# A change to a kernel

A Trainium2 kernel in raw Bass. Each change is traced through the code before it is run; then its result is given, and at the end why.

## The inputs

From the reference program:

~~~python
D_MODEL = 1024
BATCH = 1
SEQ = 512
DEPTH = 1
DEC_BATCH = 8
DEC_SEQ = 16
PAST_LEN = 128
CHUNK = 64
D_CONV = D_MODEL
CONV_W = 3
RET_HEADS = 4
RET_DK = D_MODEL // RET_HEADS
RET_DV = D_MODEL // RET_HEADS
D_RET_V = RET_HEADS * RET_DV
D_MIX = D_MODEL
ROPE_BASE = 10000.0
PEER_HEADS = 8
N_KEYS = 128
N_EXPERTS = N_KEYS * N_KEYS
PEER_TOPK = 16
D_KEY = 256
D_HALF = D_KEY // 2
PEER_BLOCK = 128
EPS = 1e-6
IN_SPLITS = (D_CONV, D_CONV, D_CONV, RET_HEADS * RET_DK, RET_HEADS * RET_DK, D_RET_V, D_RET_V, D_MIX, D_MIX)
D_IN = 3 * D_CONV + 2 * RET_HEADS * RET_DK + 2 * D_RET_V + 2 * D_MIX
kernel_name = 'hybrid_conv_retention_peer_stream_step'
_drawn_inputs = setup_inputs
def setup_inputs(seed: int = 0) -> dict:
    key = jax.random.key(seed)
    ks = jax.random.split(key, 15)
    nrm = jax.random.normal
    f32 = jnp.float32
    return {
        'x_prompt': nrm(ks[0], (BATCH, SEQ, D_MODEL), f32),
        'x_sample': nrm(ks[1], (DEC_BATCH, DEC_SEQ, D_MODEL), f32),
        'state_conv': nrm(ks[2], (DEPTH, DEC_BATCH, CONV_W - 1, D_CONV), f32),
        'state_ret': nrm(ks[3], (DEPTH, DEC_BATCH, RET_HEADS, RET_DK, RET_DV), f32) * RET_DK ** -0.5,
        'norm1_g': 1.0 + 0.02 * nrm(ks[4], (DEPTH, D_MODEL), f32),
        'w_in': nrm(ks[5], (DEPTH, D_MODEL, D_IN), f32) * D_MODEL ** -0.5,
        'conv_w': nrm(ks[6], (DEPTH, CONV_W, D_CONV), f32) * CONV_W ** -0.5,
        'w_out': nrm(ks[7], (DEPTH, D_MIX, D_MODEL), f32) * D_MIX ** -0.5,
        'norm2_g': 1.0 + 0.02 * nrm(ks[8], (DEPTH, D_MODEL), f32),
        'peer_wq': nrm(ks[9], (DEPTH, D_MODEL, PEER_HEADS * D_KEY), f32) * D_MODEL ** -0.5,
        'peer_subkeys': nrm(ks[10], (DEPTH, 2, N_KEYS, D_HALF), f32) * D_HALF ** -0.5,
        'peer_u': nrm(ks[11], (DEPTH, N_EXPERTS, D_MODEL), f32) * D_MODEL ** -0.5,
        'peer_v': nrm(ks[12], (DEPTH, N_EXPERTS, D_MODEL), f32) * PEER_HEADS ** -0.5,
        'final_g': 1.0 + 0.02 * nrm(ks[13], (D_MODEL,), f32),
    }
def setup_inputs(seed=0):
    import zlib
    import numpy as np
    out = dict(_drawn_inputs(seed))
    spreads = {}
    factors = {}
    for name, (base, spread) in spreads.items():
        noise = np.random.default_rng([zlib.crc32(name.encode()), seed]).standard_normal(out[name].shape)
        drawn = base * np.exp(spread * noise) if base else spread * noise
        out[name] = __import__('jax').numpy.asarray(drawn.astype(out[name].dtype))
    for name, factor in factors.items():
        out[name] = (out[name] * factor).astype(out[name].dtype)
    return out
~~~

## The kernel

This version passes the check below. Parts that the changes do not touch are left out, as marked.

~~~python
from contextlib import ExitStack
import numpy as np
import concourse.bass as bass
from concourse import mybir
from concourse.alu_op_type import AluOpType as ALU
F32 = mybir.dt.float32
F32R = mybir.dt.float32r
BF16 = mybir.dt.bfloat16
U32 = mybir.dt.uint32
ACT = mybir.ActivationFunctionType
AX = mybir.AxisListType
ds = bass.ds
P = 128
D = 1024
KT = D // P
PROMPT, STREAMS, STEP = 512, 8, 16
T = PROMPT + STREAMS * STEP
TT = T // P
PT = PROMPT // P
HALF = T // 2
PAST = 128
CONV_W = 3
HEADS, DK, DV = 4, 256, 256
PH, NKEY, TOPK = 8, 128, 16
SIDES = 2 * PH
KW = 6
GROUP = 4
# ... lines 28 to 30 left out
A_MIX = 9 * KT
# ... lines 32 to 37 left out
LOWEST = -3.0e38
NS = 2
ND = TT - NS
SD = NS * P
TD = T - SD
NB = TD // GT
ROWS = NS * P
PAIR = 2
NPAIR = ROWS // PAIR
SLOTS = 14
UP_BANKS = 2
EXP_AT = (10, 23, 48, 74, 99)
SCORES_AT = {1: 11, 2: 24, 3: 58, 4: 84}
# ... lines 51 to 56 stand in the diff
NPAIR_U = 4 * GAP
def rows_order():
    order = [("u", r) for r in range(PAIR)]
# ... lines 60 to 105 left out
class Line:
    def __init__(self, eng, sem):
        self.eng, self.sem, self.base, self.n = eng, sem, 0, 0
    def turn(self, i, per):
        self.start, self.per = self.base + self.n, per
        self.base, self.n = self.start + i * per, 0
    def close(self, turns):
        assert self.n == self.per, (self.n, self.per)
        self.base, self.n = self.start + turns * self.per, 0
# ... lines 115 to 117 left out
    def then(self, ins):
        self.mark(ins)
        self.eng.wait_ge(self.sem, self.base + self.n)
# ... lines 121 to 127 stand in the diff
            return nc.alloc_sbuf_tensor_at(f"b{names[0]}", shape, dt, offset=off)
        def take(cursor, shape, dt):
            n = int(np.prod(shape[1:])) * (2 if dt == BF16 else 4)
            n = (n + 31) // 32 * 32
            t = at(cursor[0], shape, dt)
# ... lines 133 to 135 left out
        def sem(name):
            return ctx.enter_context(nc.semaphore(name))
        base = [(nc.sbuf_base + 63) // 64 * 64]
        h_from = base[0]
        h_hi = take(base, [P, KT, T], F32R)
        h_lo = take(base, [P, KT, T], F32R)
        x = take(base, [P, TT, D], F32)
        raw = take(base, [P, GROUP, D], F32)
        wa_from = base[0]
        wa_hi = [take(base, [P, D], F32R) for _ in range(GROUP)]
# ... lines 146 to 151 stand in the diff
        rms = take(base, [P, TT], F32)
        rstd = take(base, [P, TT], F32)
        eps = take(base, [P, 1], F32)
        nothing = take(base, [P, 1], F32)
        after = base[0]
        r = [after]
        yret = take(r, [P, KT, T], F32)
# ... lines 159 to 193 left out
        wb = [top - 8 * D * 4]
        assert c[0] <= wb[0]
        wb_hi, wb_lo = [], []
        for u in range(GROUP):
            wb_hi.append(take(wb, [P, D], F32R))
            wb_lo.append(take(wb, [P, D], F32R))
# ... lines 200 to 206 stand in the diff
        k1T = take(k, [P, TD], F32)
        k2T = take(k, [P, TD], F32)
        wT = take(k, [P, TD], F32)
        iotaK = take(k, [P, NKEY], F32)
        iota16 = take(k, [P, TOPK], F32)
        skT = take(k, [P, 2, NKEY], F32)
        row_id = take(k, [P, NS, PH * TOPK], U32)
        row_g = take(k, [P, NS, PH * TOPK], F32)
# ... lines 215 to 247 left out
        ps = ctx.enter_context(nc.psum_tensor("ps", [P, 8, 512], F32))
        gates = nc.dram_tensor("gates", [NB, P, NKEY, GT], F32).ap()
        acts = nc.dram_tensor("acts", [NKEY, P, TD], F32).ap()
# ... lines 251 to 258 left out
        peer_consts = sem("retrieval_consts_loaded")
        x_loaded = [sem(f"x_loaded{i}") for i in range(TT)]
# ... lines 261 to 264 left out
        xs_ready = sem("xs_ready")
# ... lines 266 to 307 left out
        gt_stored = [sem(f"gt_stored{i}") for i in range(2)]
        g_loaded = [sem(f"g_loaded{v}") for v in range(2)]
        al_loaded = [sem(f"al_loaded{v}") for v in range(2)]
# ... lines 311 to 316 stand in the diff
        row_done = sem("row_added")
        y_ready = sem("y_ready")
        y_stored = [sem(f"y_stored{i}") for i in range(2)]
        fin_loaded = sem("fin_loaded")
        N_W0 = A_MIX
        N_WQ = N_W0 + N_WOUT
        A_U = A_MIX + A_WQ
        A_V = A_U + NKEY
# ... lines 325 to 328 left out
        def _(sp):
            def tile_in(u, src, turn_, first=False):
                if not first:
                    sp.wait_ge(lo_ready, turn_ * GROUP + (u + 1 - GROUP))
# ... lines 333 to 338 stand in the diff
                tile_in(u, io["w_in"][u, :, :], 0, first=True)
            for t, n in ((cos, "cos"), (sin, "sin"), (g16, "g16"), (ones, "ones"), (g2, "norm2_g")):
                sp.dma_start(t[:, :], io[n]).then_inc(ret_consts, 16)
            sp.dma_start(kcol[:, :, :].rearrange("p a b -> p (a b)"), io["kcol"]).then_inc(ret_consts, 16)
            for u in range(GROUP):
                tile_in(u, io["w_in"][GROUP + u, :, :], 1)
            def state_of(name, h, s):
                return io[name][ds(h, 1), :, s, :, :].rearrange("o p a b -> (o p) a b")
            def states_out(g, which):
                for s in which:
                    sp.wait_ge(st_ready, g * (1 + STREAMS) + (s + 1))
                    if s == 0:
                        sp.dma_start(io["sp_out"][ds(g, 1), :, :, :].rearrange("o p a b -> (o p) (a b)"),
                                     sp_new[:, :]).then_inc(sp_stored, 16)
                    else:
                        sp.dma_start(state_of("ss_out", g, s - 1), s_in[:, s - 1, :, :]).then_inc(st_stored[s - 1], 16)
            STATES = {4: range(3), 5: range(3, 6), 6: range(6, 9)}
# ... lines 356 to 361 stand in the diff
                        for dst, n, w in ((dec, "dec", PROMPT), (dec_s, "dec_s", P), (gq, "gq", P)):
                            sp.dma_start(dst[:, :], io[n][:, ds(h * w - w, w)]).then_inc(tabs_loaded, 16)
                    if not first:
                        states_out(h - 2, STATES.get(t, ()))
                    if t == 7:
                        for s in range(STREAMS):
                            if not first:
                                sp.wait_ge(st_stored[s], h * 16 - 16)
                            sp.dma_start(s_in[:, s, :, :], state_of("s_in", h - 1, s)).then_inc(s_loaded[s], 16)
            head_in(1, True)
            with sp.Fori(2, HEADS + 1) as h:
                head_in(h, False)
# ... lines 374 to 386 stand in the diff
                else:
                    sp.wait_ge(a_used, A_MIX + i - 3)
                sp.dma_start(raw[:, i % GROUP, :], src).then_inc(loaded[i % GROUP], 16)
            def acts_out(e):
                sp.wait_ge(evac, A_U + e + 1)
                sp.dma_start(tile_of(acts, e), spill[:, e % 2, :]).then_inc(a_stored[e % 2], 16)
# ... lines 393 to 401 left out
            for i in range(2):
                sp.wait_ge(gt_stored[i], 16 * (NB // 2))
                sp.wait_ge(a_stored[i], 16 * (NKEY // 2))
            def group_in(g):
                if g >= 2:
                    sp.wait_ge(p_ready, (g - 1) * GROUP)
                src = gates[:, :, g * GROUP:(g + 1) * GROUP, :].rearrange("b p k t -> p b (k t)")
                sp.dma_start(gr[:, g % 2, :, :, :].rearrange("p b k t -> p b (k t)"), src).then_inc(g_loaded[g % 2], 16)
                src = acts[g * GROUP:(g + 1) * GROUP, :, :].rearrange("k p t -> p k t")
                sp.dma_start(al[:, g % 2, :, :], src).then_inc(al_loaded[g % 2], 16)
# ... lines 412 to 419 left out
            sp.wait_ge(row_done, ROWS)
            sp.dma_start(fin_g[:, :], io["final_g"]).then_inc(fin_loaded, 16)
            for tt in range(TT):
                sp.wait_ge(y_ready, tt + 1)
                sp.dma_start(io["y"][tt * P:(tt + 1) * P, :], fin_y[:, tt % 2, :]).then_inc(y_stored[tt % 2], 16)
            sp.wait_ge(y_stored[0], 16 * ((TT + 1) // 2))
            sp.wait_ge(y_stored[1], 16 * (TT // 2))
        @block.gpsimd
        def _(pool):
# ... lines 429 to 452 left out
                low(A, u, N_W0 + GROUP + u)
            for n, (kind, r_) in enumerate(ORDER):
# ... lines 455 to 466 stand in the diff
        def _(act):
            def high_a(u, n, a, ring_free=True):
# ... lines 469 to 479 left out
            def out_of_psum(dst, par, func, a):
                act.wait_ge(a_used, a + 1)
                nc.scalar.activation(two(dst), tile_psum(par), func).then_inc(evac, 1)
            def norm_row(which, tt):
# ... lines 484 to 488 left out
                nc.scalar.activation(rms[:, tt:tt + 1], ss[:, tt:tt + 1], ACT.Sqrt, bias=eps[:, 0:1],
                                     scale=1.0 / D).then_inc(rms_ready, 1)
            def scale_rows(which, tt, xs_):
# ... lines 492 to 494 left out
                nc.scalar.activation(xs_[:, tt % 2, :], x[:, tt, :], ACT.Copy,
                                     scale=rstd[:, tt:tt + 1]).then_inc(xs_ready, 1)
            act.dma_start(ident[:, :], io["ident"]).then_inc(consts, 16)
            act.dma_start(g1[:, :], io["norm1_g"]).then_inc(consts, 16)
            act.wait_ge(eps_ready, 1)
            for tt in range(TT):
                act.wait_ge(x_loaded[tt], 16)
# ... lines 502 to 507 left out
            def retention_step(g, t):
                if t in (1, 2):
                    for tt in range(4) if t == 1 else [4]:
                        act.wait_ge(kvT_done, g * TT + (tt + 1))
                        nc.scalar.activation(kv[:, tt, :], ps[:, 4 + tt % 4, :], ACT.Copy).then_inc(kv_ready, 1)
                if t == 4:
                    for et in range(2):
                        act.wait_ge(o_done, g * 2 + (et + 1))
                        nc.scalar.activation(o_sb[:, et, 0:PROMPT], ps[:, 6 - 2 * et, :], ACT.Copy).then_inc(o_ready, 1)
                if t == 7:
                    act.wait_ge(cross_done, g * STREAMS + STREAMS)
                    for et in range(2):
                        nc.scalar.activation(o_sb[:, et, PROMPT:T], ps[:, 7 - 2 * et, 0:P], ACT.Copy).then_inc(o_ready, 1)
# ... lines 521 to 523 left out
            def retention_end(g):
                act.wait_ge(st_ready, g * 9 + 9)
                act.wait_ge(ms_done, g + 1)
                nc.scalar.activation(two(sq[0]), ps[:, 5:8:2, 0:HALF], ACT.Sqrt, bias=eps[:, 0:1]).then_inc(orms_ready, 1)
            def head_tile(h, t, first=False, second=False):
# ... lines 529 to 536 left out
                if t < 4:
                    dst = qk_raw[:, t, :]
# ... lines 539 to 542 left out
                elif t < 6:
                    dst = vT[:, t - 4, :]
                else:
                    dst = yret[:, ds(h * 2 + (t - 6), 1), :].rearrange("p o t -> p (o t)")
                out_of_psum(dst, t % 2, ACT.Silu if t >= 6 else ACT.Copy, h * 8 + t)
            def gb_tile(t):
                a = HEADS * 8 + t
                high_a((t + 2) % GROUP, a + 2, a + 2)
                if t == 0:
                    retention_end(HEADS - 2)
                    act.wait_ge(qk_ready, 2 * HEADS)
# ... lines 554 to 567 left out
            def conv_tile(ct, u, first=False):
                if u == 0 and not first:
                    act.wait_ge(c_used, ct)
                out_of_psum(c_in[:, u, :], u % 2, ACT.Sigmoid if u == 3 else ACT.Copy, ct * GROUP + (HEADS * 8 + KT + u))
            def conv_tiles(ct, first=False):
                for u in range(GROUP):
                    a = ct * GROUP + (HEADS * 8 + KT + u)
                    high_a((u + 2) % GROUP, a + 2, a + 2)
                    if first and u == 0:
                        act.wait_ge(gate_used, KT)
                        act.dma_start(convw[:, :, :].rearrange("p a b -> p (a b)"), io["conv_w"]).then_inc(conv_consts, 16)
                        act.dma_start(sconv[:, :, :].rearrange("p a b -> p (a b)"), io["state_conv"]).then_inc(conv_consts, 16)
# ... lines 580 to 586 left out
            for s in [sp_stored] + st_stored:
                act.wait_ge(s, 16 * HEADS)
# ... lines 589 to 600 left out
            act.dma_start(io["newc"], newc[:, :, :].rearrange("p a b -> p (a b)")).then_inc(out_stored, 16)
            for tt in range(TT):
                act.wait_ge(acc_added, 2 * (tt + 1))
                norm_row(1, tt)
                if tt < TT - 1:
                    scale_rows(1, tt, xs2)
# ... lines 607 to 613 stand in the diff
            for s in range(SIDES):
                out_of_psum(qpT[:, s, :], s % 2, ACT.Copy, A_MIX + s)
            def up_evac(e):
# ... lines 617 to 619 left out
                nc.scalar.activation(spill[:, e % 2, :], ps[:, 2 + e % UP_BANKS, 0:TD], ACT.Gelu).then_inc(evac, 1)
# ... lines 621 to 626 left out
            def gate_out(n):
# ... lines 628 to 634 left out
                src = ps[:, 4 + n % 4, :].rearrange("p (t k) -> p k t", t=4)
                at_ = (n % 8) * 4
                nc.scalar.activation(gts[blk_ % 2][:, :, at_:at_ + 4], src, ACT.Copy).then_inc(gt_ready, 1)
# ... lines 638 to 656 left out
            for tt in range(TT):
                if tt < NS:
                    act.wait_ge(row_done, (tt + 1) * P)
                else:
                    act.wait_ge(acc_added, 10 + 2 * (tt - NS + 1))
                norm_row(2, tt)
        @block.vector
        def _(dve):
            line = Line(dve, dve_chain)
            def then(ins, s, value):
                ins.then_inc(s, 1)
                dve.wait_ge(s, value)
# ... lines 669 to 678 left out
            def split_rows(which, tt, hf_, gain):
                for b in range(2):
# ... lines 681 to 684 left out
                    src = ps[:, b, :].rearrange("p (k t) -> p k t", k=4)
# ... lines 686 to 699 left out
            def rotate(h, src, dst, n):
                a, b = qk_raw[:, src, :], qk_raw[:, src + 1, :]
                line.then(nc.vector.tensor_tensor(dst[:, 0, :], a, cos[:, :], ALU.mult))
                line.then(nc.vector.tensor_tensor(dst[:, 1, :], a, sin[:, :], ALU.mult))
                line.then(nc.vector.tensor_tensor(a, b, sin[:, :], ALU.mult))
# ... lines 705 to 717 stand in the diff
                    bank, n = [5, 6, 7, 4, 5][j], att_n[j]
# ... lines 719 to 724 stand in the diff
                for s in range(KW - PT):
                    stream_keys(g, s)
# ... lines 727 to 732 stand in the diff
                then(nc.vector.tensor_scalar(kw[:, (PT + s) % KW, :], kv[:, PT, 0:DK], key_decay(g, PT + s), None,
                                             ALU.mult), kw_ready, g * 12 + (PT + s + 1))
            def prompt_state(g, first):
                dve.wait_ge(st_done, g * 9 + 1)
                if not first:
                    dve.wait_ge(sp_stored, g * 16)
                then(nc.vector.tensor_copy(sp_new[:, :], ps[:, 6, :]), st_ready, g * 9 + 1)
# ... lines 740 to 748 left out
            def outputs(g):
# ... lines 750 to 758 left out
                for et in range(2):
                    yr = yret[:, ds(g * 2 + et, 1), :].rearrange("p o t -> p (o t)")
                    line.then(nc.vector.tensor_tensor(o_sb[:, et, :], o_sb[:, et, :], r_, ALU.mult))
                    then(nc.vector.tensor_tensor(yr, yr, o_sb[:, et, :], ALU.mult), yret_ready, g * 2 + (et + 1))
            def gb_times(t):
                dve.wait_ge(evac, HEADS * 8 + t + 1)
# ... lines 765 to 781 stand in the diff
            line.close(1)
            with dve.Fori(2, HEADS) as h:
# ... lines 784 to 802 stand in the diff
            uv = ub[:, 2 + PROMPT:UB].rearrange("p (b s) -> p b s", b=STREAMS)
            C_PER = 2 + 1 + 3 + 1 + 3 + 1
# ... lines 805 to 812 stand in the diff
                line.then(nc.vector.tensor_tensor(uv[:, :, 2:], streams_of(cc[:, PROMPT:T]), streams_of(ch[:, PROMPT:T]), ALU.mult))
                line.then(nc.vector.tensor_copy(uv[:, :, 0:2], sconv[:, ds(ct, 1), :].rearrange("p o (b s) -> p (o b) s", b=STREAMS)))
                w = [convw[:, ds(ct, 1), i:i + 1].rearrange("p o t -> p (o t)") for i in range(CONV_W)]
# ... lines 816 to 843 stand in the diff
                        between[n // 2]()
            def norm_step(tt):
                if tt < TT:
                    row_factor(1, tt)
                if tt:
# ... lines 849 to 859 stand in the diff
                every = list(enumerate(zip(rows, less)))
                settle()
                for s, (row, _) in every:
                    last = nc.vector.max(values[:, s, 0:8], row)
                line.then(last)
                settle()
                for s, (row, low) in every:
                    last = nc.vector.match_replace(low, values[:, s, 0:8], row, LOWEST)
                line.then(last)
                settle()
                for s, (row, low) in every:
                    nc.vector.max(values[:, s, 8:16], low)
                    last = nc.vector.max_index(places[:, s, 0:8], values[:, s, 0:8], row)
                line.then(last)
                settle()
                for s, (_, low) in every:
                    last = nc.vector.max_index(places[:, s, 8:16], values[:, s, 8:16], low)
# ... lines 877 to 921 left out
            def picks_out(tt):
# ... lines 923 to 927 left out
                nc.vector.tensor_copy(wT[:, tok], ps[:, 4, 2 * P:3 * P]).then_inc(pickT_used, 1)
                dve.wait_ge(pickT_used, i + 1)
            acc = ps[:, 0:2, :].rearrange("p a b -> p (a b)")
            def dot(r_):
                n = PLACE["u", r_]
                dve.wait_ge(row_in[n % SLOTS], 16 * (n // SLOTS + 1))
# ... lines 934 to 936 left out
            def pair_step(b):
                for i in range(PAIR):
# ... lines 939 to 947 left out
                    dve.wait_ge(row_in[n % SLOTS], 16 * (n // SLOTS + 1))
# ... lines 949 to 982 left out
            for tt in range(NS, TT):
                first = (tt - NS) * GAP
# ... lines 985 to 1021 left out
        def _(pe):
            def product(u, par, n, a, wait_evac=True, rows_from=None):
# ... lines 1024 to 1026 left out
                for hv in range(2):
# ... lines 1028 to 1032 left out
                    for k in range(KT):
# ... lines 1034 to 1036 left out
                        last = nc.tensor.matmul(out, wa_lo[u][:, cols], h_hi[:, k, tok], start=False, stop=(k == KT - 1))
                last.then_inc(a_used, 1)
            def by_token(lhs, rhs, stage, odd, ready, first=False, between=()):
                between = list(between)
                for n in range(10):
                    tt, dh = n // 2, n % 2
# ... lines 1043 to 1047 left out
                    for i, ((lh, ll), (rh, rl)) in enumerate(zip(lhs, rhs)):
# ... lines 1049 to 1053 left out
                        last = nc.tensor.matmul(out, lh[:, tok], rl[:, cols], start=False, stop=e_)
# ... lines 1055 to 1057 left out
            def turn_rows(which, tt, xs_):
                pe.wait_ge(xs_ready, which * TT + tt + 1)
                for b in range(2):
                    if tt:
                        pe.wait_ge(h_ready if which else h_split, which * 2 * TT + 2 * (tt - 1) + b + 1)
                    for k in range(4):
                        cols = slice((4 * b + k) * P, (4 * b + k + 1) * P)
                        last = nc.tensor.transpose(ps[:, b, k * P:(k + 1) * P], xs_[:, tt % 2, cols], ident[:, :])
# ... lines 1066 to 1071 left out
            def turn_kv(tt):
                for i, src in enumerate((kT[:, 0, :], kT[:, 1, :], vT[:, 0, :], vT[:, 1, :])):
                    last = nc.tensor.transpose(ps[:, 4 + tt % 4, i * P:(i + 1) * P], src[:, tt * P:(tt + 1) * P], ident[:, :])
                last.then_inc(kvT_done, 1)
            def score(j):
                n, bank, q0 = att_n[j], [5, 6, 7, 4, 5][j], j * P
                for d in range(2):
                    last = nc.tensor.matmul(ps[:, bank, 0:n], kT[:, d, q0:q0 + P], qT[:, d, q0:q0 + n],
                                            start=(d == 0), stop=(d == 1))
                last.then_inc(att_done, 1)
            def stream(g, s):
                pe.wait_ge(s_loaded[s], g * 16 + 16)
                for et in range(2):
                    for d in range(2):
                        last = nc.tensor.matmul(
# ... lines 1087 to 1093 left out
                for d in range(2):
                    last = nc.tensor.matmul(ps[:, bank, d * DV:(d + 1) * DV], kw[:, (PT + s) % KW, d * P:(d + 1) * P],
                                            kv[:, PT, DK:DK + DV], start=True, stop=True)
                last.then_inc(st_done, 1)
            def retention_step(g, t, first=False):
# ... lines 1099 to 1117 left out
                if t == 3:
                    pe.wait_ge(att_ready, g * 5 + 5)
                    for et in range(2):
                        cols = slice(DK + et * P, DK + (et + 1) * P)
                        for j in range(PT):
                            last = nc.tensor.matmul(ps[:, 6 - 2 * et, j * P:PROMPT], kv[:, j, cols],
                                                    att[:, att_at[j]:att_at[j] + att_n[j]], start=(j == 0), stop=(j == PT - 1))
                        last.then_inc(o_done, 1)
                if t == 4:
                    pe.wait_ge(o_ready, g * 4 + 2)
                    pe.wait_ge(kw_ready, g * 12 + PT)
                    for d in range(2):
                        for j in range(PT):
                            last = nc.tensor.matmul(ps[:, 6, d * DV:(d + 1) * DV], kw[:, j, d * P:(d + 1) * P],
                                                    kv[:, j, DK:DK + DV], start=(j == 0), stop=(j == PT - 1))
                    last.then_inc(st_done, 1)
# ... lines 1134 to 1140 left out
                if t == 7:
                    pe.wait_ge(sq_ready, g * 2 + 2)
                    for hv in range(2):
                        for et in range(2):
                            last = nc.tensor.matmul(ps[:, 5 + 2 * hv, 0:HALF], ones[:, :],
                                                    sq[et][:, hv * HALF:(hv + 1) * HALF], start=(et == 0), stop=(et == 1))
                    last.then_inc(ms_done, 1)
# ... lines 1148 to 1170 left out
            pe.wait_ge(evac, A_MIX)
            pe.wait_ge(yret_ready, 2 * HEADS)
            by_token([(m_hi[:, kk, :], m_lo[:, kk, :]) for kk in range(KT)], wb + wa, 0, 0, w_out_ready, first=True,
                     between=[lambda tt=tt: norm_step(tt) for tt in range(TT)])
            norm_step(TT)
            def plain_tile(i):
                n = N_WQ + i
# ... lines 1178 to 1183 stand in the diff
                    pe.wait_ge(evac, A_MIX + s - 1)
                for hv in range(2):
                    for k in range(KT):
# ... lines 1187 to 1193 stand in the diff
                    pe.wait_ge(s_used, tt)
                if tt > NS:
                    pe.wait_ge(pickT_used, tt - NS)
                for s in range(SIDES):
                    last = nc.tensor.matmul(ps[:, 4 + s // 4, (s % 4) * NKEY:(s % 4 + 1) * NKEY],
                                            qpT[:, s, tt * P:(tt + 1) * P], skT[:, s % 2, :], start=True, stop=True)
                last.then_inc(s_done, 1)
            def picks_turned(tt):
                pe.wait_ge(pick_ready, tt - NS + 1)
                for i in range(3):
                    last = nc.tensor.transpose(ps[:, 4, i * P:(i + 1) * P], pick[:, i, :], ident[:, :])
                last.then_inc(pickT_done, 1)
            def up(e):
# ... lines 1207 to 1209 left out
                for k in range(KT):
                    last = nc.tensor.matmul(ps[:, 2 + e % UP_BANKS, 0:TD], w[:, k * P:(k + 1) * P], h2[:, k, SD:T],
                                            start=(k == 0), stop=(k == KT - 1))
                last.then_inc(a_used, 1)
            def scatter(blk_):
                par = blk_ % 2
                pe.wait_ge(onehot_ready, blk_ + 1)
                for q in range(2):
# ... lines 1218 to 1222 left out
                    for w in range(4):
                        b = q * 4 + w
                        last = nc.tensor.matmul(ps[:, 4 + n % 4, w * NKEY:(w + 1) * NKEY], eq2[:, par, b, :],
                                                ew[:, par, b, :], start=True, stop=True)
                    last.then_inc(onehot_used, 1)
# ... lines 1228 to 1240 left out
            for e in range(NKEY):
                w = plain_tile(A_WQ + NKEY + e)
                pe.wait_ge(p_ready, e + 1)
                for i in range(ND):
                    for dh in range(2):
                        last = nc.tensor.matmul(ps[:, 2 + 2 * i + dh, :], p32[:, e % GROUP, i * P:(i + 1) * P],
                                                w[:, dh * 512:(dh + 1) * 512], start=(e == 0), stop=(e == NKEY - 1))
                last.then_inc(a_used, 1)
# ... lines 1249 to 1252 left out
def kernel(x_prompt, x_sample, state_conv, state_ret, norm1_g, w_in, conv_w, w_out, norm2_g,
# ... lines 1254 to 1259 left out
    x = np.concatenate([np.asarray(x_prompt).reshape(-1, D), np.asarray(x_sample).reshape(-1, D)])
    arrays = {
        "x": x,
        "w_in": column_tiles(w_in[0])[w_in_order()],
        "w_out": np.asarray(w_out[0]).reshape(KT, P, D),
        "wq": column_tiles(peer_wq[0]),
        "u_t": np.asarray(peer_u[0]).reshape(NKEY, P, KT, P).transpose(0, 3, 2, 1).reshape(NKEY, P, D),
# ... lines 1267 to 1274 stand in the diff
        "s_in": np.asarray(state_ret[0]).reshape(STREAMS, HEADS, 2, P, DV).transpose(1, 3, 0, 2, 4),
        "skT": np.asarray(peer_subkeys[0]).transpose(2, 0, 1).reshape(P, -1),
    }
    arrays.update(tables())
    arrays = {k: np.ascontiguousarray(v) for k, v in arrays.items()}
    nc = bacc.Bacc("TRN2", target_bir_lowering=False, num_devices=1)
    io, named = {}, {}
    for name, a in arrays.items():
        named["in_" + name] = a
        io[name] = nc.dram_tensor("in_" + name, a.shape, mybir.dt.from_np(a.dtype), kind="ExternalInput").ap()
    for name, shape in OUTS.items():
        io[name] = nc.dram_tensor("out_" + name, shape, F32, kind="ExternalOutput").ap()
# ... lines 1287 to 1290 left out
    sp = got["out_sp_out"].transpose(0, 2, 1, 3).reshape(1, 1, HEADS, DK, DV)
# ... lines 1292 to 1294 left out
~~~

## The check

Each version is built for the chip and then run in the instruction-level simulator with its race detector on. The run must end, and the outputs must be finite and agree with the reference within bounds. A version can fail by a data race, a semaphore race, a deadlock, NaN or inf, wrong values, a read of memory that it has not written, or a refusal by the build. The simulator fills memory that was never written with NaN and refuses most reads of bytes that still belong to an earlier tile.

## Change 1, to the kernel above

~~~diff
--- before.py
+++ after.py
@@ -51,6 +51,12 @@
 PICKT_AT = {2: 51, 3: 77, 4: 102}
 GATE_AT = 104
 GAP = 12
+TURN_IN = (3, 3, 2, 3, 2, 2, 2, 1)
+PER_HEAD = sum(TURN_IN)
+PER_CONV = 6
+TURNED_GB = 2 + PER_HEAD
+TURNED_CONV = HEADS * PER_HEAD + TURNED_GB
+N_CONV = (NKEY - TURNED_CONV) // PER_CONV
 def pair_at(b):
     gap = b // GAP
     return (25, 51, 77)[gap] + b % GAP if gap < 3 else GATE_AT + 2 * (b - 3 * GAP)
@@ -121,7 +127,8 @@
 def build_program(nc, io):
     ctx = ExitStack()
     with ctx:
-        io["v_rows"] = io["peer_v"].rearrange("e p d -> (e p) d")
+        v_rows = io["peer_v"].rearrange("e p d -> (e p) d")
+        u_rows = nc.dram_tensor("u_rows", [NKEY * P, D], F32).ap()
         names = [0]
         def at(off, shape, dt):
             names[0] += 1
@@ -146,6 +153,8 @@
         wa_lo = [take(base, [P, D], F32R) for _ in range(GROUP)]
         ident = take(base, [P, P], F32)
         ones = take(base, [P, P], F32)
+        u_in = [x[:, i, :] for i in range(3)]
+        u_turned = [x[:, 3 + i, :] for i in range(2)]
         g1 = take(base, [P, KT], F32)
         g2 = take(base, [P, KT], F32)
         ss = take(base, [P, TT], F32)
@@ -200,7 +209,6 @@
         h2 = at(h_from, [P, KT, T], F32)
         xs2 = at(h_from + KT * T * 4, [P, 2, D], F32)
         h_row = at(h_from + KT * T * 4 + 8192, [P, NS, D], F32)
-        g_row = at(h_from + KT * T * 4 + 16384, [P, D], F32)
         slot_from = [wa_from + i * 8192 for i in range(4)] + [top - 16384, top - 8192, h_from + KT * T * 4]
         slots = [at(o_ + 4 * D * half, [P, D], F32) for o_ in slot_from for half in range(2)]
         k = [after]
@@ -311,6 +319,11 @@
         a_stored = [sem(f"a_stored{i}") for i in range(2)]
         p_ready = sem("p_ready")
         rows_ready = sem("row_numbers_ready")
+        u_loaded = [sem(f"u_tile_loaded{i}") for i in range(3)]
+        turned = sem("u_tile_turned")
+        u_stored = [sem(f"u_rows_stored{i}") for i in range(2)]
+        hrow_done = sem("h_rows_done")
+        hrow_ready = sem("h_rows_ready")
         row_in = [sem(f"row_loaded{i}") for i in range(SLOTS)]
         dot_one = sem("row_dot_done")
         act_done = sem("row_gelu_done")
@@ -333,6 +346,19 @@
                 sp.dma_start(raw[:, u, :], src).then_inc(loaded[u], 16)
             def tile_of(t, i):
                 return t[ds(i, 1), :, :].rearrange("o p f -> (o p) f")
+            u_rows_of = u_rows.rearrange("(e n i) (b f) -> e b i n f", e=NKEY, n=4, b=4)
+            def turn_out(m, r=0, per=0):
+                sp.wait_ge(turned, r * per + (m + 1))
+                src = u_turned[m % 2].rearrange("p (n f) -> p n f", n=4)
+                for b in range(4):
+                    dst = u_rows_of[ds(r * per + m, 1), b, :, :, :].rearrange("o i n f -> (o i) n f")
+                    sp.dma_start(dst, src[32 * b:32 * b + 32, :, :]).then_inc(u_stored[m % 2], 16)
+            def turn_in(m, r=0, per=0, first=False):
+                if not first:
+                    sp.wait_ge(turned, r * per + (m - 2))
+                sp.dma_start(u_in[m % 3], tile_of(io["u_t"], r * per + m)).then_inc(u_loaded[m % 3], 16)
+                if not first:
+                    turn_out(m - 3, r, per)
             for tt in range(TT):
                 sp.dma_start(x[:, tt, :], io["x"][tt * P:(tt + 1) * P, :]).then_inc(x_loaded[tt], 16)
             for u in range(GROUP):
@@ -356,6 +382,11 @@
             def head_in(h, first, states=True):
                 for t in range(8):
                     tile_in(t % GROUP, tile_of(io["w_in"], h * 8 + t), h * 2 + t // GROUP)
+                    if first and t == 0:
+                        sp.wait_ge(xs_ready, TT)
+                    for i in range(TURN_IN[t]):
+                        n = sum(TURN_IN[:t]) + i
+                        turn_in(n, 0 if first else h - 1, PER_HEAD, first and n < 3)
                     if t == 3:
                         if not first:
                             sp.wait_ge(qg_ready, h * 2 - 2)
@@ -374,13 +405,24 @@
             for t in range(8):
                 n = (HEADS + 1) * 8 + t
                 tile_in(t % GROUP, io["w_in"][n, :, :], n // GROUP)
+                for i in range(TURN_IN[t] + (t in (5, 6))):
+                    turn_in(HEADS * PER_HEAD + sum(TURN_IN[:t]) + (t > 5) + (t > 6) + i)
                 states_out(HEADS - 1, STATES.get(t, ()))
             with sp.Fori((HEADS + 2) * 2, A_MIX // GROUP) as i:
                 for u in range(GROUP):
                     tile_in(u, tile_of(io["w_in"], i * GROUP + u), i)
+                    for j in range(PER_CONV * u // GROUP, PER_CONV * (u + 1) // GROUP):
+                        turn_in(TURNED_CONV + j, i - (HEADS + 2) * 2, PER_CONV)
+            for e in range(NKEY - 3, NKEY):
+                turn_out(e)
             for i in range(N_WOUT // GROUP):
                 for u in range(GROUP):
                     tile_in(u, io["w_out"][i * GROUP + u, :, :], N_W0 // GROUP + i)
+                if i == 0:
+                    for b in range(2):
+                        sp.wait_ge(u_stored[b], 64 * (NKEY // 2))
+                    for tt in range(TT):
+                        sp.dma_start(x[:, tt, :], io["x"][tt * P:(tt + 1) * P, :]).then_inc(x_loaded[tt], 16)
             def plain_in(i, src):
                 if i < GROUP:
                     sp.wait_ge(lo_ready, N_WQ + i - 3)
@@ -455,12 +497,14 @@
                 if kind == "u" and r_ % P == 0:
                     pool.wait_ge(rows_ready, r_ // P + 1)
                 if n == 0:
+                    for i in range(2):
+                        pool.wait_ge(u_stored[i], 64 * (NKEY // 2))
                     pool.wait_ge(a_used, A_MIX + 1)
                 if n >= SLOTS:
                     had, r_had = ORDER[n - SLOTS]
                     pool.wait_ge(dot_one if had == "u" else row_done, r_had + 1)
                 nc.gpsimd.indirect_dma_start(
-                    slots[n % SLOTS][:, :], None, io["u_rows"] if kind == "u" else io["v_rows"],
+                    slots[n % SLOTS][:, :], None, u_rows if kind == "u" else v_rows,
                     bass.IndirectOffsetOnAxis(ap=row_id[:, r_ // P, r_ % P:r_ % P + 1], axis=0),
                 ).then_inc(row_in[n % SLOTS], 16)
         @block.scalar
@@ -607,7 +651,7 @@
             act.wait_ge(out_stored, 16)
             scale_rows(1, TT - 1, xs2)
             for t, n in ((skT[:, :, :].rearrange("p a b -> p (a b)"), "skT"), (iota16[:, :], "iota16"),
-                         (iotaK[:, :], "iota128"), (g_row[:, :], "norm2_row")):
+                         (iotaK[:, :], "iota128")):
                 if n == "skT":
                     act.wait_ge(h_ready, 4 * TT)
                 act.dma_start(t, io[n]).then_inc(peer_consts, 16)
@@ -705,13 +749,20 @@
                 line.then(nc.vector.tensor_tensor(dst[:, 0, :], dst[:, 0, :], a, ALU.subtract))
                 line.then(nc.vector.tensor_tensor(a, b, cos[:, :], ALU.mult))
                 then(nc.vector.tensor_tensor(dst[:, 1, :], dst[:, 1, :], a, ALU.add), qk_ready, h * 2 + n)
+            def turn(m, n, r=0, per=0):
+                for i in range(m, m + n):
+                    dve.wait_ge(u_loaded[i % 3], r * (per // 3 * 16) + 16 * (i // 3 + 1))
+                    if i >= 2 or per:
+                        dve.wait_ge(u_stored[i % 2], r * (per // 2 * 64) + 64 * (i // 2))
+                    nc.vector.transpose(u_turned[i % 2].rearrange("p (n k j) -> p n k j", n=4, k=KT),
+                                        u_in[i % 3].rearrange("p (k n i) -> p n k i", k=KT, n=4)).then_inc(turned, 1)
             def rotate_q(h):
                 dve.wait_ge(evac, h * 8 + 2)
                 rotate(h, 0, qT, 1)
             def rotate_k(h):
                 dve.wait_ge(evac, h * 8 + 4)
                 rotate(h, 2, kT, 2)
-            def scores(g):
+            def scores(g, r):
                 dve.wait_ge(tabs_loaded, g * 48 + 48)
                 for j in range(PT + 1):
                     dve.wait_ge(att_done, g * 5 + (j + 1))
@@ -719,6 +770,8 @@
                     then(nc.vector.tensor_tensor(att[:, att_at[j]:att_at[j] + n], ps[:, bank, 0:n],
                                                  dec[:, 0:n] if j < PT else dec_s[:, :], ALU.mult),
                          att_ready, g * 5 + (j + 1))
+                    if j in (2, 4):
+                        turn(j // 4, 1, r, PER_HEAD)
                 for s in range(PT):
                     then(nc.vector.tensor_scalar(kw[:, s, :], kv[:, s, 0:DK], key_decay(g, s), None, ALU.mult),
                          kw_ready, g * 12 + (s + 1))
@@ -727,6 +780,7 @@
                 for i in range(2):
                     then(nc.vector.tensor_tensor(qg[i], qT[:, i, PROMPT:T], gq[:, :], ALU.mult),
                          qg_ready, g * 2 + (i + 1))
+                turn(2, 2, r, PER_HEAD)
             def key_decay(g, s):
                 return kcol[:, ds(g, 1), s:s + 1].rearrange("p o t -> p (o t)")
             def stream_keys(g, s):
@@ -765,17 +819,27 @@
                 nc.vector.tensor_tensor(yret[:, t, :], yret[:, t, :], qk_raw[:, t % GROUP, :],
                                         ALU.mult).then_inc(gate_used, 1)
             dve.wait_ge(ret_consts, 16 * 6)
+            turn(0, 6)
             rotate_q(0)
+            turn(6, 6)
             rotate_k(0)
+            turn(12, 6)
             def head_round(h, first):
                 g = h - 1
-                scores(g)
+                scores(g, h)
                 rotate_q(h)
+                turn(4, 2, h, PER_HEAD)
                 rotate_k(h)
+                turn(6, 2, h, PER_HEAD)
                 prompt_state(g, first)
+                turn(8, 2, h, PER_HEAD)
                 for s in range(STREAMS):
                     stream_state(g, s)
+                    if s % 2 == 0:
+                        turn(10 + s // 2, 1, h, PER_HEAD)
+                turn(14, 2, h, PER_HEAD)
                 outputs(g)
+                turn(16, 2, h, PER_HEAD)
             R_PER = 2 * 5 + 1 + 3 + 2
             line.turn(0, R_PER)
             head_round(1, True)
@@ -784,19 +848,28 @@
                 line.turn(h - 2, R_PER)
                 head_round(h, False)
             line.close(HEADS - 2)
-            scores(HEADS - 1)
+            scores(HEADS - 1, HEADS)
+            n_gb = HEADS * PER_HEAD
             for t in range(4):
                 gb_times(t)
+                turn(n_gb + 4 + t, 1)
             prompt_state(HEADS - 1, False)
+            turn(n_gb + 8, 2)
             for s in range(2):
                 stream_state(HEADS - 1, s)
+                turn(n_gb + 10 + s, 1)
             gb_times(4)
             gb_times(5)
             for s in range(2, STREAMS):
                 stream_state(HEADS - 1, s)
+                if s % 2:
+                    turn(n_gb + 11 + s // 2, 1)
+            turn(n_gb + 15, 2)
             outputs(HEADS - 1)
+            turn(n_gb + 17, 1)
             gb_times(6)
             gb_times(7)
+            turn(n_gb + 18, 2)
             dve.wait_ge(conv_consts, 16 * 2)
             dve.wait_ge(gate_used, KT)
             line.then(nc.vector.memset(ub[:, 0:2], 0.0))
@@ -805,8 +878,7 @@
             cvs = cv[:, 2 + PROMPT:UB].rearrange("p (b s) -> p b s", b=STREAMS)[:, :, 0:STEP]
             def streams_of(t):
                 return t.rearrange("p (b s) -> p b s", b=STREAMS)
-            with dve.Fori(0, KT) as ct:
-                line.turn(ct, C_PER)
+            def conv_round(ct, turning):
                 cc, ch, cb, ga = (c_in[:, i, :] for i in range(4))
                 dve.wait_ge(evac, ct * 4 + (HEADS * 8 + KT + 2))
                 line.then(nc.vector.tensor_tensor(ub[:, 2:2 + PROMPT], cc[:, 0:PROMPT], ch[:, 0:PROMPT], ALU.mult))
@@ -816,28 +888,47 @@
                 line.then(nc.vector.tensor_scalar(cv[:, 0:CW], ub[:, 0:CW], w[0], None, ALU.mult))
                 line.then(nc.vector.scalar_tensor_tensor(cv[:, 0:CW], ub[:, 1:1 + CW], w[1], cv[:, 0:CW], ALU.mult, ALU.add))
                 line.then(nc.vector.scalar_tensor_tensor(cv[:, 0:CW], ub[:, 2:2 + CW], w[2], cv[:, 0:CW], ALU.mult, ALU.add))
+                if turning:
+                    turn(TURNED_CONV + 0, 2, ct, PER_CONV)
                 nr = newc[:, ds(ct, 1), :].rearrange("p o t -> p (o t)")
                 line.then(nc.vector.tensor_copy(nr[:, 0:2], ub[:, PROMPT:PROMPT + 2]))
                 nc.vector.tensor_copy(nr[:, 2:].rearrange("p (b s) -> p b s", b=STREAMS), uv[:, :, STEP:]).then_inc(newc_ready, 1)
+                if turning:
+                    turn(TURNED_CONV + 2, 1, ct, PER_CONV)
                 dve.wait_ge(newc_ready, ct + 1)
                 dve.wait_ge(evac, ct * 4 + (HEADS * 8 + KT + 3))
                 line.then(nc.vector.tensor_tensor(y[:, 0:PROMPT], cv[:, 0:PROMPT], cb[:, 0:PROMPT], ALU.mult))
                 line.then(nc.vector.tensor_tensor(streams_of(y[:, PROMPT:T]), cvs, streams_of(cb[:, PROMPT:T]), ALU.mult))
+                if turning:
+                    turn(TURNED_CONV + 3, 1, ct, PER_CONV)
                 dve.wait_ge(evac, ct * 4 + (HEADS * 8 + KT + 4))
                 line.then(nc.vector.tensor_tensor(y[:, :], y[:, :], ga, ALU.mult))
                 nc.vector.tensor_tensor(y[:, :], y[:, :], yret[:, ds(ct, 1), :].rearrange("p o t -> p (o t)"), ALU.add).then_inc(c_used, 1)
                 dve.wait_ge(c_used, ct + 1)
+                if turning:
+                    turn(TURNED_CONV + 4, 1, ct, PER_CONV)
                 mh = m_hi[:, ds(ct, 1), :].rearrange("p o t -> p (o t)")
                 ml = m_lo[:, ds(ct, 1), :].rearrange("p o t -> p (o t)")
                 line.then(nc.vector.tensor_scalar(mh, y[:, :], 1.0, None, ALU.mult))
                 nc.vector.tensor_tensor(ml, y[:, :], mh.bitcast(F32), ALU.subtract).then_inc(m_ready, 1)
                 dve.wait_ge(m_ready, ct + 1)
-            line.close(KT)
+                if turning:
+                    turn(TURNED_CONV + 5, 1, ct, PER_CONV)
+            with dve.Fori(0, N_CONV) as ct:
+                line.turn(ct, C_PER)
+                conv_round(ct, True)
+            line.close(N_CONV)
+            with dve.Fori(N_CONV, KT) as ct:
+                line.turn(ct - N_CONV, C_PER)
+                conv_round(ct, False)
+            line.close(KT - N_CONV)
             def add_products(stage, odd, between=()):
                 between = list(between)
                 for n in range(10):
                     tt, dh = n // 2, n % 2
                     dve.wait_ge(acc_done, stage * 10 + (n + 1))
+                    if dh == 0:
+                        dve.wait_ge(x_loaded[tt], 32)
                     sl = x[:, tt, dh * 512:(dh + 1) * 512]
                     nc.vector.tensor_tensor(sl, sl, ps[:, acc_bank(n, odd), :], ALU.add).then_inc(acc_added, 1)
                     if n % 2 and n < 2 * len(between):
@@ -849,11 +940,15 @@
                     split_rows(1, tt - 1, None, g2)
             add_products(0, 0, [lambda tt=tt: norm_step(tt) for tt in range(TT)])
             norm_step(TT)
-            dve.wait_ge(peer_consts, 16 * 4)
+            dve.wait_ge(peer_consts, 16 * 3)
             dve.wait_ge(h_ready, 4 * TT)
             for tt in range(NS):
-                line.then(nc.vector.scalar_tensor_tensor(h_row[:, tt, :], x[:, tt, :], rstd[:, tt:tt + 1], g_row[:, :],
-                                                         ALU.mult, ALU.mult))
+                for b in range(2):
+                    dve.wait_ge(hrow_done, 2 * tt + b + 1)
+                    dst = h_row[:, tt, :].rearrange("p (b k j) -> p k b j", b=4, k=KT)[:, 4 * b:4 * b + 4, :, :]
+                    src = ps[:, 4 + 2 * tt + b, :].rearrange("p (k b j) -> p k b j", k=4, b=4)
+                    nc.vector.tensor_copy(dst, src).then_inc(hrow_ready, 1)
+            dve.wait_ge(hrow_ready, 2 * NS)
             def settle():
                 line.mark(nc.vector.memset(nothing[:, 0:1], 0.0))
             def top_sixteen(rows, less, values, places):
@@ -1178,6 +1273,12 @@
                 pe.wait_ge(loaded[i % GROUP], 16 * (n // GROUP + 1))
                 return raw[:, i % GROUP, :]
             pe.wait_ge(h_ready, 4 * TT)
+            for tt in range(NS):
+                for b in range(2):
+                    for k in range(4):
+                        last = nc.tensor.transpose(ps[:, 4 + 2 * tt + b, k * P:(k + 1) * P],
+                                                   h2[:, 4 * b + k, tt * P:(tt + 1) * P], ident[:, :])
+                    last.then_inc(hrow_done, 1)
             for s in range(SIDES):
                 w = plain_tile(s)
                 if s >= 2:
@@ -1187,7 +1288,8 @@
                         last = nc.tensor.matmul(ps[:, 2 * (s % 2) + hv, 0:HALF], w[:, k * P:(k + 1) * P],
                                                 h2[:, k, hv * HALF:(hv + 1) * HALF], start=(k == 0), stop=(k == KT - 1))
                 last.then_inc(a_used, 1)
-            pe.wait_ge(peer_consts, 16 * 4)
+            pe.wait_ge(peer_consts, 16 * 3)
+            pe.wait_ge(hrow_ready, 2 * NS)
             pe.wait_ge(evac, A_U)
             def scores(tt):
                 if tt:
@@ -1267,8 +1369,6 @@
         "peer_v": np.asarray(peer_v[0]).reshape(NKEY, P, D),
         "norm1_g": np.asarray(norm1_g[0]).reshape(KT, P).T,
         "norm2_g": np.asarray(norm2_g[0]).reshape(KT, P).T,
-        "u_rows": np.asarray(peer_u[0]),
-        "norm2_row": np.broadcast_to(np.asarray(norm2_g[0])[None, :], (P, D)),
         "final_g": np.broadcast_to(np.asarray(final_g)[None, :], (P, D)),
         "conv_w": np.asarray(conv_w[0]).reshape(CONV_W, KT, P).transpose(2, 1, 0).reshape(P, -1),
         "state_conv": np.asarray(state_conv[0]).reshape(STREAMS * 2, KT, P).transpose(2, 1, 0).reshape(P, -1),
~~~

### Trace

1. The diff in order.
 - Constants: `TURN_IN` sums to 18, so PER_HEAD=18, TURNED_GB=20, TURNED_CONV=4*18+20=92, N_CONV=(128-92)//6=6.
 - `u_rows` becomes a DRAM scratch tensor [16384,1024], written by the kernel.
 - `u_in` is x[:,0..2], `u_turned` is x[:,3..4]; `g_row` goes.
 - New semaphores: u_loaded[3], turned, u_stored[2], hrow_done, hrow_ready.
 - SP: `turn_out`, `turn_in`, calls in the head, gb and conv loops, a tail of three stores, a second load of x.
 - Pool: two waits on u_stored before the first gather.
 - ACT: peer_consts has three loads, not four.
 - DVE: `turn` with 32x32 transposes, spread through the rounds; conv loop split 6+2; `add_products` waits x_loaded 32; h_row filled from PSUM banks 4 to 7.
 - PE: transposes of h2 into banks 4 to 7, and a wait on hrow_ready.
 - Host: u_rows and norm2_row removed.

2. Count of tiles. SP: the first head call is h=1 with r=0, then h=2..4 with r=1..3 (`Fori(2, HEADS + 1)`), so 72 tiles. The gb loop adds 18+2 = 20, tiles 72..91. Conv: i from 12 to A_MIX//4=18, six trips of six, tiles 92..127. The offsets for PER_CONV*u//4 are 0,1,3,4,6, which is 0..5. The gb offset `(t > 5) + (t > 6)`: t=5 base 13 with 3 items gives 13,14,15; t=6 base 15+1 with 3 gives 16,17,18; t=7 base 17+2 with 1 gives 19. The count is contiguous.

3. DVE count. Before the rounds: 0..17. head_round h=1..3: scores gives 0,1 (j=2 gives 0, j=4 gives 1), then 2,3; 4,5; 6,7; 8,9; streams s=0,2,4,6 give 10..13; 14,15; 16,17. Total 18, with r=h. After: scores(3, r=4) covers 72..75. Then n_gb+4..7, 8..9, 10,11; s=3,5,7 give 12,13,14; 15,16; 17; 18,19. Total 20. Conv: 0,1,2,3,4,5 per trip for six trips. In order, 128 in all.

4. Semaphore values with r. u_loaded[i%3]: per//3*16 = 96 per round for 18, with 18%3=0. r=1,i=0: 96+16 = the seventh load of slot 0, tile 18, correct. Conv starts at TURNED_CONV=92: i=92 gives slot 2, 16*31, the 31st load; tiles 2,5,..,92 are 31. Per round 6//3*16=32, two loads per slot. u_stored: 64*(i//2), tile i waits stores of tile i-2; tile 2 waits 64, tile 0's store. r adds 9*64=576, and conv adds 192. For `i >= 2 or per` with r=1,i=0: 576, nine stores of slot 0 (tiles 0..16). Correct. In the unrolled part with per=0, i is absolute, hence also right.

5. `turn_in` waits: m with per=18, r=1, m=0: wait turned >= 16, i.e. tiles 0..15 done; slot 0 last held tile 15. `turn_out(m-3)` with m=0, r=1: waits turned 18-2=16 and writes tile 15, using `u_turned[m % 2]` with m=-3: -3%2=1, tile 15%2=1. `u_stored[-3%2]`=1 agrees. u_rows_of index ds(18-3). For conv, m=92+j absolute plus r*6; parity holds since both 6 and 18 are even, and 6%3=0 for u_in. For r=0, n<3, no wait and no out; tile 3 waits turned>=1, and emits tile 0. The tail emits 125..127. All stored.

6. Does a load into x tiles start before ACT's first use of x ends? `first and t == 0` waits xs_ready>=TT. The scaled reading of x[:,TT-1] precedes that increment. norm_row also reads x; norm_row(0,tt) precedes scale_rows on the same queue in name, but may be left out. ACT is in order and its later rms_ready feeds rstd, which gates scale_rows, so the square completes before. DVE writes to u_turned occur after u_loaded, so ordered after xs_ready transitively. Closed, as far as the printed lines show.

7. Deadlock question: SP is one in-order queue and waits `turned` in the middle of weight loading. head_in(1): h=1 t=0 loads w_in tile 8 needing lo_ready turn 2, which needs early tiles multiplied. Turns 0..17 on DVE: 0..5 come before rotate_q(0), 6..11 before rotate_k(0), 12..17 before head_round(1). head_in(1): at t=0, inputs 0,1,2 free; t=1 (3..5) waits turned>=1..3; these need DVE only after ret_consts, already issued. turn_out on SP follows each. Tile 2 on DVE needs stores of tile 0, issued in turn_in(3). Turned(3) needs tile 2, so turn_in(5) waits turned>=3, satisfied after turn_in(3) emitted tile 0. Good. Tile 5 needs the store of tile 3, issued by turn_in(6) in t=2, after tile_in(t=2) of head 1 (w_in 10). Does that need DVE's rotate_q(0), which stands after turn 5? tile_in waits lo_ready of use 6 (tile 7 is in raw slot reuse): 2*4+2+1-4=7. lo_ready 7 means w_in tile 6 was lowered, needing its wa buffer free by a_used around tile 2, whose PSUM needs evac of tile 0/1; ACT evac into qk_raw for head 0 needs no rotation. head 0 product order needs 8 tiles; tiles 4..7 go to vT and yret. Fine.

8. Later: tile 17 on DVE needs stores of 15, issued by turn_in of tile 18, which is in head_in(2) t=0, after head_in(1) has run to its end and w_in tile 16 has been loaded. rotate_q(1) is on DVE after scores(0) after turn(12..17). So question: does the SP reach tile 18 without DVE passing turn 17? SP needs lo_ready through 4*4+1-4 = 13, i.e. w_in use 12 (head 1 t=4) lowered, its wa buffer freed at about a_used of tile 8 to 9. Head 1 tiles t=0,1 evacuate into qk_raw[0,1], which needs rotate_q(0) complete: it comes after turn 5. qk_raw[2,3] needs rotate_k(0), after turn 11, before 12. Product for tile 10 waits evac of 8. Retention step t=1.. in PE for tile 9+ may wait DVE's scores (att_ready) at t=3, tile 11, which stands after turn 17.

9. Exact slack. head_in(1) also waits at t==3 only in not-first; for t==7, s_in loads have no wait. So SP's only bar to tile_in(0) of head 2 is lo_ready>=13 (use 12 lowered). Use 12 needs high_a, issued by ACT in head_tile at tile a with `high_a((t+2)..., a+2, a+2)` as in gb_tile: use 12 is split when processing tile 10 (h=1,t=2). ACT gets to tile 10 after out_of_psum of tile 9 and retention_step(0,1) at t=1,2, which waits kvT_done from PE. kvT needs qk_ready 2 from rotate_k(0), before turn 12. Its wait at high_a for tile n needs a_used of n-4=8. So use 12 lowers without scores(0). Tile 18 then follows: `turned >= 16` needs tile 15, needing stores of 13, issued at turn_in(16) in head 1 t=6. Tile 17 (turn 17) waits store of tile 15, emitted in turn_in(18). It closes, though narrowly.

10. Steady round h=2 on SP and round h=1 on DVE. In round r=1, DVE's last are 16,17 after outputs(0); tile 35 (m=17) needs the store of 33, emitted at turn_in of tile 36, head 3 t=0, after w_in use 24 needs lo_ready 21 = use 20 lowered, split at tile 18 (h=2,t=2). But does tile 16/17 evac need rotate_q(1)? It is before turn 6 of round 1. Tile 18,19 into qk_raw[2,3] need rotate_k(1), before turn(6). kvT of round 2 needs PSUM banks 4..7 free of head 0's results, outputs(0), placed before turn 16. Good. `turn(8..)` to `turn(14,2)`: outputs(0) follows m=15, which needs the store of 13 emitted at m=16 in head 2 t=6 (sum of first six 15; t=6 items 15,16). SP in head 2 t=6 needs use 22 slot: lo_ready 19, use 18 split at tile 16 (h=2,t=0); ACT there may call retention_end(0) waiting ms_done.11. Conv round 0, j=3, run by hand. DVE `turn(TURNED_CONV + 3, 1, ct, PER_CONV)` is tile 95: it waits `u_stored[1]` >= 64*47=3008. Odd tiles 1..93 number 47, so tile 93's store must be complete. Only `turn_in(96)` calls `turn_out(93)`. The per-u ranges are u=0:{0}, u=1:{1,2}, u=2:{3}, u=3:{4,5}, so tile 96 (j=4) is issued at u=3, after `tile_in(3, tile 51, 12)`.

12. What does that `tile_in` need? lo_ready >= 12*4+(3+1-4)=48, so weight tile 47 must have been lowered. Its high part comes from ACT's `high_a((u + 2) % GROUP, a + 2, a + 2)` at a=45, i.e. ct=1, u=1. ACT's preceding u=0 step, a=44, is `conv_tile(1, 0)`, which does `act.wait_ge(c_used, ct)` with ct=1. c_used reaches 1 only at the `.then_inc(c_used, 1)` add in DVE's round 0, and that instruction stands after the j=3 turn.

13. The ring is: SP at tile 51 waits on Pool's low of tile 47; Pool on ACT's high of 47; ACT on c_used 1; DVE on tile 93's store; SP holds that store behind tile 51. The call joining conv_tile to conv_tiles is in omitted lines; the u=0 wait and the a+2 prefetch are printed, and gb_tile prints the prefetch of tile t ahead of the rest of that tile's work. Engine queues are in order (the Trainium skill's TensorE page calls ScalarE and VectorE strict FIFO), so no later instruction can slip past.

14. Remaining places. DVE transpose: 4-byte 32x32 blocks; input (n,k,i) with partition blocks and the store `src[32*b...]` to row e*128+n*32+i, column b*256+k*32+j. A column is thus permuted within d, and h_row's `(b k j)` receives d = k*128+b*32+j, the same order, so dot products agree. PE banks 4..7 hold four tiles for tt=0,1; plain_tile uses 0..3; scores wait hrow_ready 4. h2 includes the gain g2, replacing norm2_row. x reload waits for all stores, and add_products waits 32. These close.

15. Weighing: counts, parities and layouts agree, and rounds of the heads leave enough slack. The conv round does not: its fourth turn is placed ahead of c_used while the store it needs is queued behind a weight load that needs c_used. It depends on queue order and not on timing, so it should stop the run in the first conv round. A hang is forecast.

Verdict before the run: it deadlocks (chance of passing: 20 in 100).

### Result

The version deadlocked.

~~~text
DeadlockException: Deadlock detected!
simulate(): machine quiescent with 42 timeline(s) still parked — deadlock:
  core 0 I-12793: parked on SemWait { wait: SyncWait { sync_type: semaphore, id: 107, ant_name: Some("evac"), wait_mode: sem_ge_reg, wait_value: None, wait_reg: Some("PE_tmp_12683") }, receive_overhead_ns: 29 }
  core 
~~~

## Trying a fix

Steps 11 to 13 found it. The message, cut after its first timeline, shows a victim: PE's register-held wait on `evac` (semaphore 107), likely for tile 44's evacuation, which ACT withholds until `c_used`. Tile 95's turn must follow `c_used`; moving it there leaves SP's loads unchanged.

~~~diff
--- before.py
+++ after.py
@@ -900,6 +900,4 @@
                 line.then(nc.vector.tensor_tensor(y[:, 0:PROMPT], cv[:, 0:PROMPT], cb[:, 0:PROMPT], ALU.mult))
                 line.then(nc.vector.tensor_tensor(streams_of(y[:, PROMPT:T]), cvs, streams_of(cb[:, PROMPT:T]), ALU.mult))
-                if turning:
-                    turn(TURNED_CONV + 3, 1, ct, PER_CONV)
                 dve.wait_ge(evac, ct * 4 + (HEADS * 8 + KT + 4))
                 line.then(nc.vector.tensor_tensor(y[:, :], y[:, :], ga, ALU.mult))
@@ -907,5 +905,5 @@
                 dve.wait_ge(c_used, ct + 1)
                 if turning:
-                    turn(TURNED_CONV + 4, 1, ct, PER_CONV)
+                    turn(TURNED_CONV + 3, 2, ct, PER_CONV)
                 mh = m_hi[:, ds(ct, 1), :].rearrange("p o t -> p (o t)")
                 ml = m_lo[:, ds(ct, 1), :].rearrange("p o t -> p (o t)")
~~~

With `c_used` raised first, ACT can evacuate tile 44 and split tile 47, SP passes its load of tile 51, and `turn_in(96)` issues the store that tile 95's turn awaits. Each trip still turns six tiles in order, and `line` counts none of them. Turns 4 and 5 need only later loads that `c_used` has freed. The head rounds rest on left-out PE lines, and values after the hang were never checked; a pass is likely. Chance of passing: 81 in 100.

The patched version passed the check.

The pass shows the ring gone with the lag of three and the heads' turns untouched; the patched version was not run on a chip. The patch cures the fault. It gives up turning the round's fourth tile during the wait for the last evacuation. Issuing j=4 at u=2 on SP looks possible too (not run). PE's part leaned on left-out lines. "need only later loads" is false for tile 127: the closing `turn_out` loop issues tile 125's store.

## Why change 1 failed

A wait is met only if the store behind it can be issued without the waiter's own later increments, since SP and DVE each run their lines in order. Before the change, the printed conv rounds gave DVE no direct wait on an SP transfer, and the weight tiles behind a round's `evac` waits need only earlier rounds' `c_used`, so SP could stand behind `lo_ready` safely. The Trainium skill's page on debugging hangs names an unsatisfiable set of semaphore waits as a cause; a chip would hang too.

The trace in hindsight. The trace's forecast of a hang was right, and steps 11 to 13 decided it; recounted, they hold. Step 12 rests partly on the left-out call from `conv_tiles` to `conv_tile`, as step 13 admits.

Step 7 slips in a label: tile 10 reuses the `raw` slot of tile 6, not tile 7, though its count of 7 is right. Step 9's "only bar" passes over the `turned` waits of head 1's `turn_in` calls, which stand ahead of that load on SP; they are met without `scores(0)`, since DVE's turns 0 to 17 precede it. Steps 9 and 10 lean on the unprinted order in `head_tile`, and step 10 left "ACT there may call retention_end(0)" open. The patched version keeps the heads' turns and the lag of three and passes, which bears out step 15's claim of enough slack there.

To carry over. When stores share an in-order queue with other work that waits, find for each wait on a store the queue item that issues it, and follow what every wait ahead of that item needs, especially where the waiting engine's own later increment is among them.
